# A change to a kernel

A Trainium2 kernel in raw Bass. Each change is traced through the code before it is run; then its result is given, and at the end why.

## The inputs

From the reference program:

~~~python
D_MODEL = 1024
BATCH = 1
SEQ = 512
DEPTH = 2
CHUNK = 64
N_MIXERS = 2
N_A = (DEPTH + 1) // 2
N_B = DEPTH // 2
N_HEADS_A = 16
HEAD_DIM_A = D_MODEL // N_HEADS_A
Q_BLOCK = 128
D_RNN = D_MODEL
N_BLOCKS_B = 8
BLOCK_B = D_RNN // N_BLOCKS_B
CONV_B = 4
LRU_C = 8.0
D_FF = 2816
CONV_F = 3
D_PLE = 256
LN_EPS = 1e-5
ALPHA = (2.0 * DEPTH) ** 0.25
BETA = (8.0 * DEPTH) ** -0.25
kernel_name = "fox_rglru_deepnorm_convffn_hybrid"
~~~

The reference program's inputs, by name, type and shape:

~~~text
x: float32 [1, 512, 1024]
p: float32 [2, 1, 512, 256]
a_w_in: float32 [1, 1024, 3088]
a_b_f: float32 [1, 16]
a_w_out: float32 [1, 1024, 1024]
b_w_in: float32 [1, 1024, 2048]
b_conv_w: float32 [1, 4, 1024]
b_conv_b: float32 [1, 1024]
b_w_a: float32 [1, 8, 128, 128]
b_b_a: float32 [1, 8, 128]
b_w_i: float32 [1, 8, 128, 128]
b_b_i: float32 [1, 8, 128]
b_lam: float32 [1, 1024]
b_w_out: float32 [1, 1024, 1024]
f_w_up: float32 [2, 1024, 5632]
f_conv_w: float32 [2, 3, 5632]
f_conv_b: float32 [2, 5632]
f_w_down: float32 [2, 2816, 1024]
ln1_g: float32 [2, 1024]
ln1_b: float32 [2, 1024]
ln2_g: float32 [2, 1024]
ln2_b: float32 [2, 1024]
ple_w: float32 [2, 256, 1024]
ple_gate_w: float32 [2, 1024, 1024]
ple_gate_b: float32 [2, 1024]
~~~

## The kernel

This version passes the check below. Parts that the changes do not touch are left out, as marked.

~~~python
from contextlib import ExitStack
import concourse.bass as bass
from concourse import mybir
F32 = mybir.dt.float32
F32R = mybir.dt.float32r
BF16 = mybir.dt.bfloat16
ALU = mybir.AluOpType
ACT = mybir.ActivationFunctionType
AX_X = mybir.AxisListType.X
P = 128
SEQ = 512
D_MODEL = 1024
DEPTH = 2
HEADS = 16
HEAD_DIM = D_MODEL // HEADS
D_FF = 2816
D_PLE = 256
CONV_F = 3
CONV_B = 4
LN_EPS = 1e-5
ALPHA = (2.0 * DEPTH) ** 0.25
KT = D_MODEL // P
FT = D_FF // P
PAIRS = HEADS // 2
PLE_TILES = D_PLE // P
QT = SEQ // P
UNIT = KT * P
OUT_TOGETHER = 5
SHIFT_TILES = 3
SLOTS = 4
TURN_AT = 2
FIRST_AT = (1, 1, 4, 5, 6)
SECOND_AT = (0, 1, 3, 4, 5)
GATES_AT = (1, 4)
PARTS_AT = 4
PLE_AT = (1, 3)
EMB_READ = (0, 3, 5, 6, 7, 8, 8, 8, 8, 8)
MASKED = -3.0e38
LOG1P_TERMS = [1.0 / (2 * n + 1) for n in range(9)]
COLS = {}
def _columns():
    at = 0
    for layer in range(DEPTH):
        for name, n in (("ln1_g", KT), ("ln1_b", KT), ("ln2_g", KT), ("ln2_b", KT), ("gate_b", KT),
                        ("conv", 2 * FT * (CONV_F + 1))):
            COLS[name, layer] = at
            at += n
    for name, n in (("rg_conv", KT * (CONV_B + 1)), ("rg_ba", KT), ("rg_bi", KT), ("rg_lam", KT)):
        COLS[name] = at
        at += n
    return at
N_COLS = _columns()
class Phase:
    def __init__(self, slots, iters, widths, first, filled, lead):
        self.slots, self.iters, self.widths, self.first, self.filled, self.lead = (
            slots, iters, widths, first, filled, lead)
    def unit(self, i, r):
        return i * len(self.slots) + (self.first + r)
    def fills(self, i, r):
        s = self.slots[r]
        return i * self.slots.count(s) + (self.filled[s] + self.slots[:r + 1].count(s))
    def slot_free(self, i, r):
        return i * len(self.slots) + (self.first + r + 1 + SLOTS - self.lead[r])
    def done(self, i, r):
        return i * len(self.slots) + (self.first + r + 1 + SLOTS)
# ... lines 66 to 74 left out
    phases, first, last, filled = {}, 0, [-SLOTS] * SLOTS, [0] * SLOTS
    for name, slots, iters, widths in want:
        lead = [SLOTS] * len(slots)
        before, at = list(filled), first
# ... lines 79 to 87 left out
def hybrid_trunk_kernel(nc, xT, pT, w_square, w_down, w_forget, b_forget, w_lru, columns, outT):
    phases = plan()
    with ExitStack() as ctx:
        def sem(name):
            return ctx.enter_context(nc.semaphore(name))
        start = (nc.sbuf_base + 63) // 64 * 64
        size = 207 * 1024
        ctx.enter_context(nc.sbuf_tensor("arena", [P, size // 4], F32))
        at = [start]
        def place(name, shape, dt, where=None):
            n = 4 if dt != BF16 else 2
            for k in shape[1:]:
                n *= k
            n = (n + 63) // 64 * 64
            where = at if where is None else where
            t = nc.alloc_sbuf_tensor_at(name, shape, dt, offset=where[0])
            where[0] += n
            assert where[0] <= start + size, name
            return t
# ... lines 107 to 129 left out
        tmp = place("tmp", [P, 4, SEQ], F32)
# ... lines 131 to 174 left out
        a = [next_at]
        next_hi = place("next_hi", [P, KT, SEQ], F32R, a)
        next_lo = place("next_lo", [P, KT, SEQ], F32R, a)
        banks = [ctx.enter_context(nc.psum_tensor(f"bank{n}", [P, SEQ], F32)) for n in range(8)]
        c_dram = nc.dram_tensor("forget_rows", (HEADS, 2, SEQ), F32, kind="Internal").ap()
        unit_loaded = [sem(f"unit_loaded{s}") for s in range(SLOTS)]
        unit_split = sem("unit_split")
        unit_used = sem("unit_used")
        x_loaded = [sem(f"x_loaded{n}") for n in range(KT // 2)]
        fg_w_loaded, cols_loaded = sem("fg_w_loaded"), sem("cols_loaded")
        consts_set = sem("consts_set")
        x_hi_ready, x_lo_ready = sem("x_hi_ready"), sem("x_lo_ready")
        mix_hi_ready, mix_lo_ready = sem("mix_hi_ready"), sem("mix_lo_ready")
        fg_done, fg_chan, fg_turned, fg_abs, fg_exp, fg_steps, fg_summed, fg_rows = (
            sem(n) for n in ("fg_done", "fg_chan", "fg_turned", "fg_abs", "fg_exp", "fg_steps", "fg_summed",
                             "fg_rows"))
        fg_stored, row_loaded = sem("fg_stored"), sem("row_loaded")
        q_read, q_ready, kv_read, k_ready = sem("q_read"), sem("q_ready"), sem("kv_read"), sem("k_ready")
        vt_done, vt_read = sem("vt_done"), sem("vt_read")
        s_done, max_ready, exp_ready, probs_ready = (sem("s_done"), sem("max_ready"), sem("exp_ready"),
                                                     sem("probs_ready"))
        pt_done, pt_read, pv_done = sem("pt_done"), sem("pt_read"), sem("pv_done")
        o_read = sem("o_read")
        tile_read = {n: sem(f"{n}_read") for n in phases if n not in ("qkv", "rg")}
        part_sum, shift_done, shift_ready, parts_ready, sum_ready, mean_done, var_done, var_ready = (
            sem(n) for n in ("part_sum", "shift_done", "shift_ready", "parts_ready", "sum_ready", "mean_done",
                             "var_done", "var_ready"))
        dev_ready, diag_ready, spread_done, scaled = (
            sem(n) for n in ("dev_ready", "diag_ready", "spread_done", "scaled"))
        dist_ready, square_done = sem("dist_ready"), sem("square_done")
        conv_first, conv_done, gelu_done, h_ready, h_hi_ready, h_lo_ready = (
            sem(n) for n in ("conv_first", "conv_done", "gelu_done", "h_ready", "h_hi_ready", "h_lo_ready"))
        p_loaded, p_hi_ready, p_lo_ready, gated, emb_added = (
            sem(n) for n in ("p_loaded", "p_hi_ready", "p_lo_ready", "gated", "emb_added"))
        lru_w_loaded = [sem(f"lru_w_loaded{n}") for n in range(2)]
        lam_exp, lam_abs = sem("lam_exp"), sem("lam_abs")
        rg_first, rg_conv, rg_gates, rg_sig, rg_sqrt, rg_gelu, rg_y = (
            sem(n) for n in ("rg_first", "rg_conv", "rg_gates", "rg_sig", "rg_sqrt", "rg_gelu", "rg_y"))
        rg_x_read, rg_g_read, emb_done = sem("rg_x_read"), sem("rg_g_read"), sem("emb_done")
        stored = sem("stored")
        block = ctx.enter_context(nc.Block())
        def unit_start(widths, r):
            return sum(widths[:r % 3])
        def one(t, m):
            return t[:, m, :] if isinstance(m, int) else t[:, bass.ds(m, 1), :].rearrange("p a n -> p (a n)")
        def next_tiles(r):
            return ((), (0,), (1,), (2, 3))[r]
        @block.sync
        def _(sp):
            for n in range(KT // 4):
                sp.dma_start(x[:, 2 * n:2 * n + 2, :], xT[:, 2 * n:2 * n + 2, :]).then_inc(x_loaded[n], 16)
            square_first = [0]
            for name, ph in phases.items():
                base = square_first[0]
                n = len(ph.slots)
                with sp.Fori(0, ph.iters) as i:
                    for r, s in enumerate(ph.slots):
                        sp.wait_ge(unit_split, ph.slot_free(i, r))
                        w = ph.widths[r]
                        if name.startswith("down"):
                            c = unit_start(ph.widths, r)
                            src = w_down[bass.ds(i * (n // 3) + (int(name[-1]) * KT + r // 3), 1), :, c:c + w]
                        else:
                            src = w_square[bass.ds(i * n + (base + r), 1), :, :]
                        sp.dma_start(stage[:, s, 0:w],
                                     src.rearrange("a p n -> (a p) n")).then_inc(unit_loaded[s], 16)
                    if name == "rg":
                        for half in range(2):
                            sp.wait_ge(rg_gates, i * 2 + (half + 1))
                            sp.dma_start(w_ai[:, half, :], w_lru[bass.ds(i * 2 + half, 1), :, :]
                                         .rearrange("a p n -> (a p) n")).then_inc(lru_w_loaded[half], 16)
                if not name.startswith("down"):
                    square_first[0] += ph.iters * n
            for m in range(KT):
                sp.wait_ge(emb_added, 4 + KT + m + 1)
                sp.dma_start(outT[m], x[:, m, :]).then_inc(stored, 16)
            sp.wait_ge(stored, 16 * KT)
        @block.gpsimd
        def _(pool):
            pool.sem_inc(unit_split, SLOTS)
            pool.memset(waiter[:], 0.0)
            pool.memset(shift_of[:], 1.0 / (SHIFT_TILES * P))
            pool.memset(mean_of[:], 1.0 / D_MODEL)
            pool.memset(less_shift[:], -1.0 / P)
            pool.memset(ident[:], 1.0)
            pool.memset(ident_bf[:], 1.0)
            pool.memset(mask_bf[:], 0.0)
            pool.memset(up_to[:], 1.0)
            pool.drain()
            pool.memset(q_a[HEAD_DIM:HEAD_DIM + 2, :, :].bitcast(F32), 1.0)
            pool.drain()
            for m in (ident, ident_bf):
                pool.affine_select(out=m[:], in_=m[:], compare_op=ALU.is_equal, fill=0.0, base=0,
                                   pattern=[[-1, P]], channel_multiplier=1)
            pool.affine_select(out=up_to[:, 0:P], in_=up_to[:, 0:P], compare_op=ALU.is_ge, fill=0.0, base=0,
                               pattern=[[1, P]], channel_multiplier=-1)
            pool.affine_select(out=mask_bf[:], in_=mask_bf[:], compare_op=ALU.is_ge, fill=MASKED, base=0,
                               pattern=[[-1, P]], channel_multiplier=1)
            pool.drain()
            pool.sem_inc(consts_set, 1)
            for ph in phases.values():
                with pool.Fori(0, ph.iters) as i:
                    for r, s in enumerate(ph.slots):
                        w = ph.widths[r]
                        pool.wait_ge(unit_loaded[s], ph.fills(i, r) * 16)
                        pool.wait_ge(unit_used, ph.slot_free(i, r))
                        pool.tensor_tensor(waiter[:], waiter[:], waiter[:], ALU.mult)
                        pool.drain()
                        pool.tensor_scalar(w_hi[:, s, 0:w], stage[:, s, 0:w], 1.0, 0.0, ALU.mult, ALU.add)
                        pool.drain()
                        pool.tensor_tensor(w_lo[:, s, 0:w], stage[:, s, 0:w], w_hi[:, s, 0:w].bitcast(F32),
                                           ALU.subtract).then_inc(unit_split, 1)
        @block.tensor
        def _(pe):
            pe.sem_inc(unit_used, SLOTS)
            def unit_ready(ph, i, r):
                pe.wait_ge(unit_split, ph.done(i, r))
            def three(out, s, c, m_hi, m_lo, first, last):
                pe.matmul(out, w_hi[:, s, c:c + P], m_hi, start=first, stop=False)
                pe.matmul(out, w_hi[:, s, c:c + P], m_lo, start=False, stop=False)
                return pe.matmul(out, w_lo[:, s, c:c + P], m_hi, start=False, stop=last)
            def whole_tile(ph, i, r, bank, hi, lo, beside={}):
                unit_ready(ph, i, r)
                for k in range(KT):
                    if k - 1 in beside:
                        beside[k - 1]()
                    mm = three(banks[bank][:], ph.slots[r], k * P, hi[:, k, :], lo[:, k, :], k == 0, k == KT - 1)
                mm.then_inc(unit_used, 1)
            def norm_shift(n):
                pe.wait_ge(part_sum, n + 1)
                pe.matmul(banks[6][:], shift_of[:], part_total[:], start=True, stop=True).then_inc(shift_done, 1)
            def token_sums(c, src, weights, start, stop):
                for t in range(QT):
                    mm = pe.matmul(banks[6][:, c + t:c + t + 1], src[:, t * P:(t + 1) * P], weights,
                                   start=start and t == 0, stop=stop, skip_group_check=True)
                return mm
            def norm_parts(n, step):
                if step == 0:
                    pe.wait_ge(parts_ready, n + 1)
                    pe.matmul(banks[7][:], mean_of[:], total[:], start=True, stop=False)
                    token_sums(0, shift, less_shift[:], True, False)
                if step == 1:
                    token_sums(0, total, mean_of[:, 0:1], False, False)
                if step == 2:
                    token_sums(QT, squares, mean_of[:, 0:1], False, False)
            def norm_sums(n):
                pe.wait_ge(sum_ready, n + 1)
                pe.matmul(banks[7][:], mean_of[:], x[:, KT - 1, :], start=False, stop=True).then_inc(mean_done, 1)
                token_sums(0, x[:, KT - 1, :], mean_of[:, 0:1], False, True)
                pe.wait_ge(square_done, (n + 1) * KT)
                token_sums(QT, dist[:, (KT - 1) % 2, :], mean_of[:, 0:1], False, True).then_inc(var_done, 1)
            def norm_spread(n):
                for t in range(QT):
                    pe.wait_ge(diag_ready, n * QT + t + 1)
                    mm = pe.matmul(banks[6][:, t * P:(t + 1) * P], mean_of[:], dist[:, 0, t * P:(t + 1) * P],
                                   start=True, stop=True, skip_group_check=True)
                mm.then_inc(spread_done, 1)
# ... lines 332 to 337 left out
            def turn_forget():
                pe.wait_ge(consts_set, 1)
                pe.wait_ge(fg_chan, 1)
                for t in range(QT):
                    mm = pe.transpose(banks[6][:, t * HEADS:(t + 1) * HEADS], z_chan[:, t * P:(t + 1) * P],
                                      ident[0:HEADS, 0:HEADS])
                mm.then_inc(fg_turned, 1)
            def sum_forget():
                pe.wait_ge(fg_steps, 1)
                for t in range(QT):
                    mm = pe.matmul(banks[7][0:HEADS, t * P:SEQ], fg[:, 5, t * HEADS:(t + 1) * HEADS],
                                   up_to[:, 0:SEQ - t * P], start=(t == 0), stop=(t == QT - 1),
                                   skip_group_check=True)
                mm.then_inc(fg_summed, 1)
            qkv = phases["qkv"]
            S_AT = [(3, 384), (4, 0), (3, 0), (2, 0)]
            def project(j, r, bank, beside={}):
                whole_tile(qkv, j, r, bank, x_hi, x_lo, beside)
# ... lines 356 to 371 left out
            PT_AT = [(5, 0), (6, 0), (5, 0), (5, 256)]
            def turn_probs(j, h, step):
                if step == 0:
                    pe.wait_ge(probs_ready, j * 2 + (h + 1))
                pe.wait_ge(pt_read, j * 6 + (h * 3 + max(step, 1)))
                for kt in ((0,), (1,), (2, 3))[step]:
                    bank, c = PT_AT[kt]
                    for t in range(kt, QT):
                        a0 = (t * (t + 1) // 2 + kt) * P
                        mm = pe.transpose(banks[bank][:, c + (t - kt) * P:c + (t - kt + 1) * P],
                                          probs[:, h, a0:a0 + P], ident[:])
                mm.then_inc(pt_done, 1)
            def sum_values(j, h, tiles):
                if h == 0 and tiles[0] == 0:
                    pe.wait_ge(vt_read, j + 1)
                for kt in tiles:
                    w, c0 = (QT - kt) * P, sum(QT - t for t in range(kt)) * P
                    pe.wait_ge(pt_read, j * 6 + (h * 3 + min(kt, 2) + 2))
                    mm = pe.matmul(banks[7][h * HEAD_DIM:(h + 1) * HEAD_DIM, kt * P:SEQ],
                                   v_tok[:, kt, h * HEAD_DIM:(h + 1) * HEAD_DIM], probs_t[:, c0:c0 + w],
                                   start=(kt == 0), stop=(kt == QT - 1), skip_group_check=True)
                if tiles[-1] == QT - 1:
                    mm.then_inc(pv_done, 1)
            def turn_values(j):
                pe.wait_ge(kv_read, j * 2 + 2)
                pe.wait_ge(o_read, j + 1)
                for t in range(QT):
                    mm = pe.transpose(banks[7][:, t * P:(t + 1) * P], v_chan[:, t * P:(t + 1) * P], ident[:])
                mm.then_inc(vt_done, 1)
            def head(j, h, at):
                steps = (lambda: turn_probs(j, h, 0), lambda: turn_probs(j, h, 1),
                         lambda: turn_probs(j, h, 2), lambda: sum_values(j, h, (0, 1)),
                         lambda: sum_values(j, h, (2, 3)))
                beside = {}
                for k, step in zip(at, steps):
                    beside.setdefault(k, []).append(step)
                return {k: (lambda todo=todo: [step() for step in todo]) for k, todo in beside.items()}
            pe.wait_ge(x_lo_ready, KT)
            project(0, 0, 0, {1: turn_forget})
            project(0, 1, 1, {3: sum_forget})
# ... lines 412 to 421 left out
            EARLY_OUT = [(k, r) for r in range(3) for k in range(KT - 1)]
            def early_out(r, beside):
                unit_ready(phases["out0"], 0, r)
                for k, _ in EARLY_OUT[:KT - 1]:
                    if r == 0:
                        pe.wait_ge(mix_lo_ready, k + 1)
                    three(banks[r][:], phases["out0"].slots[r], k * P, mix_hi[:, k, :], mix_lo[:, k, :],
                          k == 0, False)
                    if k in beside:
                        beside[k]()
# ... lines 432 to 438 left out
            def square_phase(name, hi, lo, hi_ready, lo_ready, count, together, wide, between=None,
# ... lines 440 to 446 left out
                for k, r, part in steps:
                    if (k, r) in started:
                        continue
                    if k == 0 and part == high:
                        unit_ready(ph, 0, r)
                        pe.wait_ge(tile_read[name], r + 1)
                        if bank_free is not None:
                            bank_free(r)
                    if (k, part) not in waited:
                        waited.add((k, part))
                        pe.wait_ge(hi_ready if part == high else lo_ready, count + k + 1)
                    s, c = ph.slots[r], k * P
                    if part == high:
# ... lines 460 to 467 left out
                with pe.Fori(1, ph.iters) as i:
                    for r in range(4):
                        pe.wait_ge(tile_read[name], i * 4 + (r + 1))
                        whole_tile(ph, i, r, r, hi, lo, beside_last if r == 3 else {})
            def down_tile(name, layer, i, half, beside={}):
                ph = phases[name]
                pe.wait_ge(tile_read[name], i * 2 + (half + 1))
                k = 0
                for part in range(3):
# ... lines 477 to 487 left out
            def down_rounds(name, layer, a, b):
                with pe.Fori(a, b) as i:
                    for half in range(2):
                        down_tile(name, layer, i, half)
            def ple_tiles(name, layer, a, b):
                ph = phases[name]
                for m in range(a, b):
                    r, c = m // 4, m % 4
                    if c == 0:
                        unit_ready(ph, 0, r)
                    pe.wait_ge(p_lo_ready, (layer + 1) * 2)
                    if m >= 4:
                        pe.wait_ge(tile_read[name], m - 3)
                    for k in range(PLE_TILES):
                        mm = three(banks[2 + m % 4][:], ph.slots[r], (c * 2 + k) * P, p_hi[:, k, :], p_lo[:, k, :],
# ... lines 503 to 507 left out
                if b == KT:
                    pe.wait_ge(tile_read[name], KT - 2)
            def rest_of_layer(layer):
                square_phase(f"out{layer}", mix_hi, mix_lo, mix_hi_ready, mix_lo_ready, layer * KT,
                             OUT_TOGETHER, 4, lambda: norm_shift(2 * layer),
                             rg_bank_free if layer else None, () if layer else EARLY_OUT,
                             {PARTS_AT + step: (lambda step=step: norm_parts(2 * layer, step)) for step in range(3)})
                norm_sums(2 * layer)
                norm_spread(2 * layer)
                square_phase(f"up{layer}", x_hi, x_lo, x_hi_ready, x_lo_ready, (layer * 3 + 1) * KT, KT, 3)
                pe.wait_ge(tile_read[f"up{layer}"], 4 + 2 * FT - 2)
                down_rounds(f"down{layer}", layer, 0, KT // 4)
                norm_shift(2 * layer + 1)
                down_rounds(f"down{layer}", layer, KT // 4, KT // 2 - 1)
                down_tile(f"down{layer}", layer, KT // 2 - 1, 0)
                down_tile(f"down{layer}", layer, KT // 2 - 1, 1,
                          {2 * KT - 4 + 2 * step: (lambda step=step: norm_parts(2 * layer + 1, step))
                           for step in range(3)})
                ple_tiles(f"ple{layer}", layer, 0, PLE_AT[0])
                norm_sums(2 * layer + 1)
                ple_tiles(f"ple{layer}", layer, PLE_AT[0], PLE_AT[1])
                norm_spread(2 * layer + 1)
                ple_tiles(f"ple{layer}", layer, PLE_AT[1], KT)
                square_phase(f"gate{layer}", x_hi, x_lo, x_hi_ready, x_lo_ready, (layer * 3 + 2) * KT, KT, 3)
            def rg_bank_free(r):
                pe.wait_ge((rg_x_read, rg_g_read)[r // 2], KT + 1 + r % 2)
# ... lines 534 to 536 left out
            def rg_gate_products(i, half):
                pe.wait_ge(rg_conv, i * 2 + (half + 1))
                pe.wait_ge(lru_w_loaded[half], (i + 1) * 16)
                pe.wait_ge(rg_sig, i * 2 + (half + 1))
                pe.matmul(banks[4 + half * 2][:], w_ai[:, half, 0:P], conv_x[:, half, :], start=True, stop=True)
                pe.matmul(banks[5 + half * 2][:], w_ai[:, half, P:2 * P], conv_x[:, half, :], start=True,
                          stop=True).then_inc(rg_gates, 1)
            def rg_round(i, first):
                for r in range(4):
                    if first:
                        pe.wait_ge(tile_read["gate0"], 4 + KT - 3 + r)
                    if r == 0 and first:
                        pe.wait_ge(x_lo_ready, 3 * KT + 1)
                    pe.wait_ge((rg_x_read, rg_g_read)[r // 2], i * 2 + (r % 2 + 1))
                    beside = {}
                    if first and r == 0:
                        beside = {k: (lambda k=k: pe.wait_ge(x_lo_ready, 3 * KT + k + 2)) for k in range(KT - 1)}
                    if r == 2:
                        beside = {GATES_AT[half]: (lambda half=half: rg_gate_products(i, half)) for half in range(2)}
# ... lines 556 to 561 left out
        def _(dve):
# ... lines 563 to 578 left out
            def norm_tile(n, m):
                xm = x[:, m, :]
                dve.tensor_tensor(dist[:, m % 2, :], xm, shift[:], ALU.subtract).then_inc(dist_ready, 1)
            def layer_norm(n, layer, g):
                def center(m):
                    dve.tensor_tensor(x[:, m, :], x[:, m, :], banks[7][:], ALU.subtract)
                dve.wait_ge(mean_done, n + 1)
                center(0)
                center(1)
                dve.wait_ge(var_done, n + 1)
                dve.tensor_copy(norm_stat[:, 0:QT], banks[6][:, 0:QT])
                dve.drain()
                dve.tensor_tensor(norm_stat[:, 0:QT], banks[6][:, 0:QT], norm_stat[:, 0:QT], ALU.mult)
                dve.drain()
                dve.tensor_tensor(norm_stat[:, QT:2 * QT], banks[6][:, QT:2 * QT], norm_stat[:, 0:QT],
                                  ALU.subtract).then_inc(var_ready, 1)
                dve.wait_ge(dev_ready, n + 1)
                dve.reciprocal(norm_stat[:, 0:QT], norm_stat[:, QT:2 * QT])
                dve.drain()
                for t in range(QT):
                    dve.tensor_scalar(dist[:, 0, t * P:(t + 1) * P], ident[:], norm_stat[:, t:t + 1],
                                      float(D_MODEL), ALU.mult, ALU.mult).then_inc(diag_ready, 1)
                center(2)
                center(3)
                dve.drain()
                dve.wait_ge(spread_done, n + 1)
                for m in range(KT + 1):
                    if m < KT:
                        c = COLS[g, layer] + m
                        dve.scalar_tensor_tensor(x[:, m, :], x[:, m, :], cols[:, c:c + 1], banks[6][:],
                                                 ALU.mult, ALU.mult).then_inc(scaled, 1)
                    if m > 0:
                        dve.wait_ge(x_hi_ready, (x_round[0] * KT) + m)
                        dve.tensor_tensor(x_lo[:, m - 1, :], x[:, m - 1, :], x_hi[:, m - 1, :].bitcast(F32),
                                          ALU.subtract).then_inc(x_lo_ready, 1)
                    if m + 4 < KT:
                        center(m + 4)
                    dve.drain()
                x_round[0] += 1
            x_round = [0]
            def residual_phase(name, n, per_round, units):
                ph = phases[name]
                def residual(i, r, add_from, add_to):
                    dve.wait_ge(unit_used, ph.done(i, (r + 1) * units - 1))
                    xm = x[:, bass.ds(i * per_round + r, 1), :].rearrange("p a n -> p (a n)") \
                        if not isinstance(i, int) else x[:, i * per_round + r, :]
                    dve.scalar_tensor_tensor(xm, xm, ALPHA, banks[r][:], ALU.mult,
                                             ALU.add).then_inc(tile_read[name], 1)
                    dve.drain()
                    if add_from is not None:
                        dve.tensor_tensor(add_to, add_from, xm, ALU.add)
                def add_square(m, first):
                    dve.wait_ge(square_done, n * KT + m + 1)
                    if first:
                        dve.tensor_copy(squares[:], dist[:, 0, :])
                    else:
                        dve.tensor_tensor(squares[:], squares[:], dist[:, m % 2, :], ALU.add)
                    dve.drain()
                tiles = [(m // per_round, m % per_round) for m in range(KT)]
                residual(*tiles[0], None, None)
                residual(*tiles[1], x[:, 0, :], part_total[:])
                residual(*tiles[2], part_total[:], part_total[:])
                dve.drain()
                dve.sem_inc(part_sum, 1)
                residual(*tiles[3], part_total[:], total[:])
                dve.wait_ge(shift_ready, n + 1)
                for m in range(KT):
                    if m == KT - 1:
                        add_square(m - 1, False)
                        dve.sem_inc(parts_ready, 1)
                        residual(*tiles[m], None, None)
                        dve.sem_inc(sum_ready, 1)
                    elif m >= 4:
                        residual(*tiles[m], total[:], total[:])
                    norm_tile(n, m)
                    if 0 < m < KT - 1:
                        add_square(m - 1, m == 1)
            for m in range(KT):
                dve.wait_ge(x_hi_ready, m + 1)
                dve.tensor_tensor(x_lo[:, m, :], x[:, m, :], x_hi[:, m, :].bitcast(F32),
                                  ALU.subtract).then_inc(x_lo_ready, 1)
            x_round[0] = 1
            dve.wait_ge(fg_done, 1)
            dve.tensor_scalar(z_chan[:], banks[5][0:HEADS, :], bf[:, 0:1], None, ALU.add).then_inc(fg_chan, 1)
            z, e, r0, r1, acc, minus_log = (fg[:, n, :] for n in range(6))
            dve.wait_ge(fg_turned, 1)
# ... lines 665 to 670 left out
            dve.drain()
            dve.scalar_tensor_tensor(minus_log, acc, 2.0, z, ALU.mult, ALU.add).then_inc(fg_steps, 1)
            lz, le, l0, l1, l2 = (lam4[:, n, :] for n in range(5))
            c = COLS["rg_lam"]
# ... lines 675 to 695 left out
            def keys_low(j):
                dve.wait_ge(kv_read, j * 2 + 1)
                for h in range(2):
                    dve.tensor_tensor(k_b[HEAD_DIM:P, h, :], banks[1][h * HEAD_DIM:(h + 1) * HEAD_DIM, :],
                                      k_a[0:HEAD_DIM, h, :].bitcast(F32), ALU.subtract)
                dve.drain()
                dve.sem_inc(k_ready, 1)
            def maxima(j, h):
                dve.wait_ge(s_done, j * 2 + (h + 1))
                for t, (bank, c) in ((3, (2, 0)), (2, (3, 0)), (0, (3, 384)), (1, (4, 0))):
                    mx = dve.tensor_reduce(stat[:, h, t:t + 1], banks[bank][:, c:c + (t + 1) * P], AX_X, ALU.max,
                                           negate=True)
                    mx.then_inc(max_ready, 1)
            def normalise(j, h):
                dve.wait_ge(exp_ready, j * 8 + (h * 4 + 5))
                dve.reciprocal(stat[:, h, 8:12], stat[:, h, 4:8])
                dve.drain()
                for t in range(QT):
                    a0, w = t * (t + 1) // 2 * P, (t + 1) * P
                    nm = dve.tensor_scalar(probs[:, h, a0:a0 + w], probs[:, h, a0:a0 + w],
                                           stat[:, h, 8 + t:9 + t], None, ALU.mult)
                dve.drain()
                dve.sem_inc(probs_ready, 1)
            def mixed(j):
                dve.wait_ge(mix_hi_ready, j + 1)
                lo = mix_lo[:, bass.ds(j, 1), :].rearrange("p a n -> p (a n)")
                hi = mix_hi[:, bass.ds(j, 1), :].rearrange("p a n -> p (a n)")
                dve.tensor_tensor(lo, banks[7][:], hi.bitcast(F32), ALU.subtract)
                dve.drain()
                dve.sem_inc(mix_lo_ready, 1)
                dve.sem_inc(o_read, 1)
# ... lines 727 to 731 left out
            dve.tensor_tensor(c_rows[:, 1, :], banks[7][0:HEADS, :], c_rows[:, 0, :].bitcast(F32),
                              ALU.subtract).then_inc(fg_rows, 1)
            keys_low(0)
            dve.wait_ge(lam_exp, 1)
# ... lines 736 to 755 left out
            def conv_ffn(layer):
                name = f"up{layer}"
                base = COLS["conv", layer]
                with dve.Fori(0, FT // 2) as i:
                    for half in range(2):
                        for part in (1, 0):
                            r = half * 2 + part
                            c = (i * 4 + r) * (CONV_F + 1) + base
                            t = tmp[:, r, :]
                            dve.wait_ge(conv_first, layer * 2 * FT + i * 4 + (half * 2 + (2 - part)))
                            dve.scalar_tensor_tensor(t[:, 1:SEQ], banks[r][:, 0:SEQ - 1], cols[:, bass.ds(c + 1, 1)],
                                                     t[:, 1:SEQ], ALU.mult, ALU.add)
                            dve.drain()
                            dve.scalar_tensor_tensor(t[:, 2:SEQ], banks[r][:, 0:SEQ - 2], cols[:, bass.ds(c, 1)],
                                                     t[:, 2:SEQ], ALU.mult, ALU.add).then_inc(conv_done, 1)
                            dve.wait_ge(conv_done, layer * 2 * FT + i * 4 + (half * 2 + (2 - part)))
                        dve.sem_inc(tile_read[name], 2)
                        n = layer * FT + i * 2 + (half + 1)
                        dve.wait_ge(gelu_done, n)
                        dve.tensor_tensor(tmp[:, half * 2, :], tmp[:, half * 2, :], tmp[:, half * 2 + 1, :],
                                          ALU.mult).then_inc(h_ready, 1)
                        dve.wait_ge(h_hi_ready, n)
                        lo = h_lo[:, bass.ds(i * 2 + half, 1), :].rearrange("p a n -> p (a n)")
                        hi = h_hi[:, bass.ds(i * 2 + half, 1), :].rearrange("p a n -> p (a n)")
                        dve.tensor_tensor(lo, tmp[:, half * 2, :], hi.bitcast(F32), ALU.subtract)\
                            .then_inc(h_lo_ready, 1)
            def embed(layer):
                for k in range(PLE_TILES):
                    dve.wait_ge(p_hi_ready, layer * 2 + k + 1)
                    dve.tensor_tensor(p_lo[:, k, :], p_in[:, k, :], p_hi[:, k, :].bitcast(F32),
                                      ALU.subtract).then_inc(p_lo_ready, 1)
            def gate(layer):
                last = layer == DEPTH - 1
                with dve.Fori(0, 2) as i:
                    for r in range(4):
                        m = i * 4 + r
                        xm = x[:, bass.ds(m, 1), :].rearrange("p a n -> p (a n)")
                        dve.wait_ge(gated, i * 4 + (layer * KT + r + 1))
                        dve.tensor_tensor(tmp[:, r, :], tmp[:, r, :],
                                          emb[:, bass.ds(m, 1), :].rearrange("p a n -> p (a n)"), ALU.mult)
                        dve.drain()
                        dve.tensor_tensor(xm, xm, tmp[:, r, :], ALU.add).then_inc(emb_added, 1)
                        dve.drain()
                        if not last:
                            for m in next_tiles(r):
                                dve.wait_ge(x_hi_ready, i * 4 + (x_round[0] * KT + m + 1))
                                dve.tensor_tensor(one(next_lo, i * 4 + m), one(x, i * 4 + m),
                                                  one(next_hi, i * 4 + m).bitcast(F32),
                                                  ALU.subtract).then_inc(x_lo_ready, 1)
                x_round[0] += not last
            def rest_of_layer(layer):
                residual_phase(f"out{layer}", 2 * layer, 4, 1)
                dve.sem_inc(tile_read[f"up{layer}"], 4)
                layer_norm(2 * layer, layer, "ln1_g")
                dve.sem_inc(tile_read[f"down{layer}"], 2)
                conv_ffn(layer)
                embed(layer)
                residual_phase(f"down{layer}", 2 * layer + 1, 2, 3)
                layer_norm(2 * layer + 1, layer, "ln2_g")
                gate(layer)
            dve.sem_inc(h_lo_ready, 2)
            dve.sem_inc(rg_x_read, 2)
            dve.sem_inc(emb_added, 4)
            for layer in range(DEPTH):
                dve.sem_inc(tile_read[f"out{layer}"], 4)
            rest_of_layer(0)
            def rg_convolve(i, half):
                c = (i * 2 + half) * (CONV_B + 1) + COLS["rg_conv"]
                dve.wait_ge(rg_first, i * 2 + (half + 1))
                for lag in range(1, CONV_B):
                    dve.scalar_tensor_tensor(conv_x[:, half, lag:SEQ], banks[half][:, 0:SEQ - lag],
                                             cols[:, bass.ds(c + (CONV_B - 1 - lag), 1)],
                                             conv_x[:, half, lag:SEQ], ALU.mult, ALU.add)
                    dve.drain()
                dve.sem_inc(rg_x_read, 1)
                dve.sem_inc(rg_conv, 1)
            def rg_input(i, half):
                dve.wait_ge(rg_sig, i * 2 + (half + 3))
                dve.tensor_tensor(gate_i[:, half, :], gate_i[:, half, :], conv_x[:, half, :], ALU.mult)
            def rg_scan(i, half):
                dve.wait_ge(rg_sqrt, i * 2 + (half + 1))
                dve.scalar_tensor_tensor(drive[:], decay[:, half, :], 1.0, half_t[:, half, :], ALU.add, ALU.mult)
                dve.drain()
                dve.tensor_tensor(drive[:], drive[:], gate_i[:, half, :], ALU.mult)
                dve.drain()
                dve.tensor_tensor_scan(state[:, half, :], decay[:, half, :], drive[:], 0.0, ALU.mult, ALU.add)
                dve.drain()
            def rg_output(i, half):
                dve.wait_ge(rg_gelu, i * 2 + (half + 1))
                dve.tensor_tensor(state[:, half, :], state[:, half, :], gelu_g[:, half, :],
                                  ALU.mult).then_inc(rg_y, 1)
            def rg_low(i, half):
                dve.wait_ge(mix_hi_ready, i * 2 + (half + 1 + KT))
                m = i * 2 + half
                dve.tensor_tensor(one(mix_lo, m), state[:, half, :], one(mix_hi, m).bitcast(F32),
                                  ALU.subtract).then_inc(mix_lo_ready, 1)
            with dve.Fori(0, KT // 2) as i:
                for step in (rg_convolve, rg_input, rg_scan, rg_output, rg_low):
# ... lines 854 to 857 left out
        def _(act):
            def norm_squares(n):
                act.wait_ge(shift_done, n + 1)
                act.copy(shift[:], banks[6][:]).then_inc(shift_ready, 1)
                for m in range(KT):
                    act.wait_ge(dist_ready, n * KT + m + 1)
                    act.activation(dist[:, m % 2, :], dist[:, m % 2, :], ACT.Square).then_inc(square_done, 1)
            def layer_norm(n, layer, b, beside=None):
                act.wait_ge(var_ready, n + 1)
                act.activation(norm_stat[:, QT:2 * QT], norm_stat[:, QT:2 * QT], ACT.Sqrt,
                               bias=LN_EPS).then_inc(dev_ready, 1)
                if beside is not None:
                    beside(-1)
                for m in range(KT):
                    c = COLS[b, layer] + m
                    act.wait_ge(scaled, n * KT + m + 1)
                    act.activation(x_hi[:, m, :], x[:, m, :], ACT.Identity, bias=cols[:, c:c + 1])
                    act.activation(x[:, m, :], x[:, m, :], ACT.Identity,
                                   bias=cols[:, c:c + 1]).then_inc(x_hi_ready, 1)
                    if beside is not None:
                        beside(m)
# ... lines 879 to 883 left out
            for m in range(KT):
                if m % 2 == 0:
                    act.wait_ge(x_loaded[m // 2], 16)
                act.copy(x_hi[:, m, :], x[:, m, :]).then_inc(x_hi_ready, 1)
            act.wait_ge(fg_abs, 1)
            act.activation(fg[:, 1, :], fg[:, 1, :], ACT.Exp, scale=-1.0).then_inc(fg_exp, 1)
# ... lines 890 to 895 left out
            def keys(j, scored):
                act.wait_ge(unit_used, phases["qkv"].done(j, 1))
                if scored:
                    act.wait_ge(s_done, j * 2)
                act.dma_start(k_a[HEAD_DIM:HEAD_DIM + 2, :, :].bitcast(F32),
                              c_dram.rearrange("(j h) s n -> j s h n", h=2)[bass.ds(j, 1), :, :, :]
                              .rearrange("a s h n -> (a s) h n")).then_inc(row_loaded, 16)
                for to in (k_a, k_b):
                    for h in range(2):
                        act.copy(to[0:HEAD_DIM, h, :], banks[1][h * HEAD_DIM:(h + 1) * HEAD_DIM, :])
                act.drain()
                act.sem_inc(kv_read, 1)
            def values(j, turned):
                act.wait_ge(unit_used, phases["qkv"].done(j, 2))
                if turned:
                    act.wait_ge(vt_done, j)
                act.copy(v_chan[:], banks[0][:]).then_inc(kv_read, 1)
            def token_values(j):
                act.wait_ge(vt_done, j + 1)
                act.copy(v_tok[:].rearrange("p t c -> p (t c)"), banks[7][:]).then_inc(vt_read, 1)
            def exponentials(j, h, weighed):
                if weighed:
                    act.wait_ge(pt_done, j * 6 - (3 - h * 3))
                for n, (t, (bank, c)) in enumerate(((3, (2, 0)), (2, (3, 0)), (0, (3, 384)), (1, (4, 0)))):
                    act.wait_ge(max_ready, j * 8 + (h * 4 + max(n + 1, 3 if n in (1, 2) else 0)))
                    a0, w = t * (t + 1) // 2 * P, (t + 1) * P
                    act.activation(probs[:, h, a0:a0 + w], banks[bank][:, c:c + w], ACT.Exp,
                                   bias=stat[:, h, t:t + 1], accum_out=stat[:, h, 4 + t:5 + t])
                    act.drain()
                    act.sem_inc(exp_ready, 1)
            def turned_probs(j, h, weighed):
                for step, (bank, a0, w) in enumerate(((5, 0, 512), (6, 512, 384), (5, 896, 384))):
                    act.wait_ge(pt_done, j * 6 + (h * 3 + step + 1))
                    if step == 0 and weighed:
                        act.wait_ge(pv_done, j * 2 + h)
                    act.copy(probs_t[:, a0:a0 + w], banks[bank][:, 0:w]).then_inc(pt_read, 1)
            def outputs(j):
                act.wait_ge(pv_done, j * 2 + 2)
                act.copy(mix_hi[:, bass.ds(j, 1), :].rearrange("p a n -> p (a n)"), banks[7][:])\
                    .then_inc(mix_hi_ready, 1)
            def attend(j, j_next, project_it, first):
                exponentials(j, 0, not first)
                token_values(j)
                exponentials(j, 1, not first)
                turned_probs(j, 0, not first)
                if project_it:
                    keys(j_next, True)
                turned_probs(j, 1, True)
                outputs(j)
                if project_it:
                    values(j_next, True)
# ... lines 947 to 954 left out
            def conv_ffn(layer):
                name = f"up{layer}"
                base = COLS["conv", layer]
                with act.Fori(0, FT // 2) as i:
                    for half in range(2):
                        act.wait_ge(unit_used, phases[name].done(i, half * 2 + 1))
                        act.wait_ge(h_lo_ready, i * 2 + (layer * FT + half + 1))
                        for part in (1, 0):
                            r = half * 2 + part
                            c = (i * 4 + r) * (CONV_F + 1) + base
                            act.activation(tmp[:, r, :], banks[r][:], ACT.Identity, bias=cols[:, bass.ds(c + 3, 1)],
                                           scale=cols[:, bass.ds(c + 2, 1)]).then_inc(conv_first, 1)
                        act.wait_ge(conv_done, i * 4 + (layer * 2 * FT + half * 2 + 1))
                        act.activation(tmp[:, half * 2 + 1, :], tmp[:, half * 2 + 1, :],
                                       ACT.Gelu_apprx_tanh).then_inc(gelu_done, 1)
                        act.wait_ge(h_ready, i * 2 + (layer * FT + half + 1))
                        act.copy(h_hi[:, bass.ds(i * 2 + half, 1), :].rearrange("p a n -> p (a n)"),
                                 tmp[:, half * 2, :]).then_inc(h_hi_ready, 1)
            def embedding_input(layer):
                act.wait_ge(unit_used, phases[f"up{layer}"].done(2 * FT // 4 - 1, 3))
                act.wait_ge(h_lo_ready, layer * FT + 2 + FT)
                act.dma_start(p_in[:], pT[layer]).then_inc(p_loaded, 16)
                act.wait_ge(p_loaded, 16 * (layer + 1))
                for k in range(PLE_TILES):
                    act.copy(p_hi[:, k, :], p_in[:, k, :]).then_inc(p_hi_ready, 1)
            def embedding(layer, a, b):
                for m in range(a, b):
                    act.wait_ge(emb_done, layer * KT + m + 1)
                    act.copy(emb[:, m, :], banks[2 + m % 4][:]).then_inc(tile_read[f"ple{layer}"], 1)
            def gate(layer):
                name = f"gate{layer}"
                with act.Fori(0, 2) as i:
                    for r in range(4):
                        act.wait_ge(unit_used, phases[name].done(i, r))
                        act.wait_ge(emb_added, i * 4 + (layer * KT + r + 1))
                        act.activation(tmp[:, r, :], banks[r][:], ACT.Sigmoid,
                                       bias=cols[:, bass.ds(i * 4 + (COLS["gate_b", layer] + r), 1)])\
                            .then_inc(gated, 1)
                        act.drain()
                        act.sem_inc(tile_read[name], 1)
                        if layer < DEPTH - 1:
                            for m in next_tiles(r):
                                act.wait_ge(emb_added, i * 4 + (4 + layer * KT + m + 1))
                                act.copy(one(next_hi, i * 4 + m), one(x, i * 4 + m)).then_inc(x_hi_ready, 1)
            def rest_of_layer(layer):
                norm_squares(2 * layer)
                layer_norm(2 * layer, layer, "ln1_b")
                conv_ffn(layer)
                embedding_input(layer)
                norm_squares(2 * layer + 1)
                act.sem_inc(tile_read[f"gate{layer}"], 4)
                layer_norm(2 * layer + 1, layer, "ln2_b",
                           lambda m: embedding(layer, EMB_READ[m + 1], EMB_READ[m + 2]))
                gate(layer)
            act.sem_inc(rg_sig, 2)
            act.sem_inc(rg_g_read, 2)
            rest_of_layer(0)
            act.wait_ge(lam_abs, 2)
            rg = phases["rg"]
            def col(c):
                return cols[:, c:c + 1] if isinstance(c, int) else cols[:, bass.ds(c, 1)]
            def rg_blocks(i, reused):
                if reused:
                    act.wait_ge(rg_y, i * 2)
                for half in range(2):
# ... lines 1020 to 1023 left out
                for half in range(2):
                    m = i * 2 + half
                    act.wait_ge(rg_gates, m + 3)
                    act.activation(gate_r[:, half, :], banks[4 + half * 2][:], ACT.Sigmoid,
                                   bias=col(m + COLS["rg_ba"]))
                    act.activation(gate_i[:, half, :], banks[5 + half * 2][:], ACT.Sigmoid,
                                   bias=col(m + COLS["rg_bi"]))
                    act.drain()
# ... lines 1032 to 1044 left out
                for half in range(2):
                    act.wait_ge(rg_y, i * 2 + (half + 1))
                    act.copy(one(mix_hi, i * 2 + half), state[:, half, :]).then_inc(mix_hi_ready, 1)
            rg_blocks(0, False)
            with act.Fori(1, rg.iters) as i:
                rg_blocks(i, True)
            rest_of_layer(1)
def _tiles(w):
    k, n = w.shape[0] // P, w.shape[1] // P
    return w.reshape(k, P, n, P).transpose(2, 1, 0, 3).reshape(n, P, k * P)
def _per_channel(v):
    return v.reshape(-1, P).T
def kernel(**inputs):
# ... lines 1058 to 1064 left out
    def rest(layer):
        up = _tiles(g["f_w_up"][layer])
        out = [up[half * FT + j] for j in range(FT) for half in range(2)]
        ple = _tiles(g["ple_w"][layer])
        out += [np.concatenate([ple[4 * n + c] for c in range(4)], axis=1) for n in range(2)]
        return out + list(_tiles(g["ple_gate_w"][layer]))
# ... lines 1071 to 1075 left out
    for layer in range(DEPTH):
# ... lines 1077 to 1097 left out
    ins = [nc.dram_tensor(n, a.shape, F32, kind="ExternalInput").ap() for n, a in arrays.items()]
    out = nc.dram_tensor("outT", (KT, P, SEQ), F32, kind="ExternalOutput").ap()
# ... lines 1100 to 1103 left out
~~~

## The check

Each version is built for the chip and then run in the instruction-level simulator with its race detector on. The run must end, and the outputs must be finite and agree with the reference within bounds. A version can fail by a data race, a semaphore race, a deadlock, NaN or inf, wrong values, a read of memory that it has not written, or a refusal by the build. The simulator fills memory that was never written with NaN and refuses most reads of bytes that still belong to an earlier tile.

## Change 1, to the kernel above

~~~diff
--- before.py
+++ after.py
@@ -204,8 +204,8 @@
         dist_ready, square_done = sem("dist_ready"), sem("square_done")
         conv_first, conv_done, gelu_done, h_ready, h_hi_ready, h_lo_ready = (
             sem(n) for n in ("conv_first", "conv_done", "gelu_done", "h_ready", "h_hi_ready", "h_lo_ready"))
-        p_loaded, p_hi_ready, p_lo_ready, gated, emb_added = (
-            sem(n) for n in ("p_loaded", "p_hi_ready", "p_lo_ready", "gated", "emb_added"))
+        p_loaded, p_hi_ready, p_lo_ready, gated, emb_added, x_kept = (
+            sem(n) for n in ("p_loaded", "p_hi_ready", "p_lo_ready", "gated", "emb_added", "x_kept"))
         lru_w_loaded = [sem(f"lru_w_loaded{n}") for n in range(2)]
         lam_exp, lam_abs = sem("lam_exp"), sem("lam_abs")
         rg_first, rg_conv, rg_gates, rg_sig, rg_sqrt, rg_gelu, rg_y = (
@@ -217,8 +217,6 @@
             return sum(widths[:r % 3])
         def one(t, m):
             return t[:, m, :] if isinstance(m, int) else t[:, bass.ds(m, 1), :].rearrange("p a n -> p (a n)")
-        def next_tiles(r):
-            return ((), (0,), (1,), (2, 3))[r]
         @block.sync
         def _(sp):
             for n in range(KT // 4):
@@ -246,7 +244,7 @@
                 if not name.startswith("down"):
                     square_first[0] += ph.iters * n
             for m in range(KT):
-                sp.wait_ge(emb_added, 4 + KT + m + 1)
+                sp.wait_ge(emb_added, KT + m + 1)
                 sp.dma_start(outT[m], x[:, m, :]).then_inc(stored, 16)
             sp.wait_ge(stored, 16 * KT)
         @block.gpsimd
@@ -785,23 +783,26 @@
                     dve.tensor_tensor(p_lo[:, k, :], p_in[:, k, :], p_hi[:, k, :].bitcast(F32),
                                       ALU.subtract).then_inc(p_lo_ready, 1)
             def gate(layer):
+                name = f"gate{layer}"
                 last = layer == DEPTH - 1
                 with dve.Fori(0, 2) as i:
                     for r in range(4):
                         m = i * 4 + r
                         xm = x[:, bass.ds(m, 1), :].rearrange("p a n -> p (a n)")
+                        gate_bank = banks[r][:]
                         dve.wait_ge(gated, i * 4 + (layer * KT + r + 1))
-                        dve.tensor_tensor(tmp[:, r, :], tmp[:, r, :],
+                        dve.tensor_tensor(gate_bank, gate_bank,
                                           emb[:, bass.ds(m, 1), :].rearrange("p a n -> p (a n)"), ALU.mult)
                         dve.drain()
-                        dve.tensor_tensor(xm, xm, tmp[:, r, :], ALU.add).then_inc(emb_added, 1)
+                        dve.tensor_tensor(xm if last else gate_bank, gate_bank, xm, ALU.add).then_inc(emb_added, 1)
+                        if not last:
+                            dve.wait_ge(x_hi_ready, i * 4 + (x_round[0] * KT + r + 1))
+                            dve.tensor_tensor(one(next_lo, m), gate_bank, one(next_hi, m).bitcast(F32),
+                                              ALU.subtract).then_inc(x_lo_ready, 1)
                         dve.drain()
                         if not last:
-                            for m in next_tiles(r):
-                                dve.wait_ge(x_hi_ready, i * 4 + (x_round[0] * KT + m + 1))
-                                dve.tensor_tensor(one(next_lo, i * 4 + m), one(x, i * 4 + m),
-                                                  one(next_hi, i * 4 + m).bitcast(F32),
-                                                  ALU.subtract).then_inc(x_lo_ready, 1)
+                            dve.wait_ge(x_kept, i * 4 + (r + 1))
+                        dve.sem_inc(tile_read[name], 1)
                 x_round[0] += not last
             def rest_of_layer(layer):
                 residual_phase(f"out{layer}", 2 * layer, 4, 1)
@@ -815,7 +816,6 @@
                 gate(layer)
             dve.sem_inc(h_lo_ready, 2)
             dve.sem_inc(rg_x_read, 2)
-            dve.sem_inc(emb_added, 4)
             for layer in range(DEPTH):
                 dve.sem_inc(tile_read[f"out{layer}"], 4)
             rest_of_layer(0)
@@ -986,16 +986,13 @@
                 with act.Fori(0, 2) as i:
                     for r in range(4):
                         act.wait_ge(unit_used, phases[name].done(i, r))
-                        act.wait_ge(emb_added, i * 4 + (layer * KT + r + 1))
-                        act.activation(tmp[:, r, :], banks[r][:], ACT.Sigmoid,
+                        act.activation(banks[r][:], banks[r][:], ACT.Sigmoid,
                                        bias=cols[:, bass.ds(i * 4 + (COLS["gate_b", layer] + r), 1)])\
                             .then_inc(gated, 1)
-                        act.drain()
-                        act.sem_inc(tile_read[name], 1)
                         if layer < DEPTH - 1:
-                            for m in next_tiles(r):
-                                act.wait_ge(emb_added, i * 4 + (4 + layer * KT + m + 1))
-                                act.copy(one(next_hi, i * 4 + m), one(x, i * 4 + m)).then_inc(x_hi_ready, 1)
+                            act.wait_ge(emb_added, i * 4 + (layer * KT + r + 1))
+                            act.copy(one(next_hi, i * 4 + r), banks[r][:]).then_inc(x_hi_ready, 1)
+                            act.copy(one(x, i * 4 + r), banks[r][:]).then_inc(x_kept, 1)
             def rest_of_layer(layer):
                 norm_squares(2 * layer)
                 layer_norm(2 * layer, layer, "ln1_b")
~~~

### Trace

1. The hunks in order.
 - Semaphores: `x_kept` is added beside `emb_added`.
 - `next_tiles` is removed; it was used only in the two `gate` functions.
 - Sync: the output wait becomes `emb_added >= KT + m + 1`, without the 4.
 - Vector `gate`: the product is formed in place in `banks[r]`. The sum goes to `banks[r]` for layer 0 and to `x` for layer 1. `next_lo` comes from `banks[r]`, and the engine now waits on `x_kept` and increments `tile_read[name]`.
 - Vector start: `dve.sem_inc(emb_added, 4)` is removed.
 - Scalar `gate`: the sigmoid is written in place in `banks[r]` and its `emb_added` wait, drain and `tile_read` increment go. For layer 0 it copies `banks[r]` to `next_hi` and then to `x`.

2. Do the `emb_added` counts agree with the removed 4? Layer 0 adds 8 and layer 1 adds 8, with no seed. Scalar waits `i * 4 + (layer * KT + r + 1)` only for layer 0: first 1, middle (i=1, r=0) 5, last 8. Each equals the Vector add of that tile. Sync waits 9 for m=0 and 16 for m=7, which are the layer 1 additions to `x[:, 0]` and `x[:, 7]`. Those adds carry `.then_inc(emb_added, 1)` themselves, so the store follows completed writes. The counts hold.

3. Does the removed scalar wait leave `tmp` unguarded? The new `gate` does not touch `tmp`, and the wait protected only its reuse. The sigmoid's new target is `banks[r]`, filled by the TensorE and awaited through `unit_used >= done(i, r)`. Nothing is left open there.

4. Can `tile_read["gate0"]` be met by the wrong increments now that two engines raise it? Scalar seeds 4 with `act.sem_inc(tile_read[f"gate{layer}"], 4)`. TensorE takes tile r of round 0 at `r + 1`, at most 4. A Vector increment comes after `gated`, which follows a matmul that already waited for at least 1, so the whole seed is there first. In round 1 the printed wait is `i * 4 + (r + 1)`: 5, 6, 7, 8, matched by the round 0 Vector increments in r order. `rg_round` waits `4 + KT - 3 + r`, that is 9 for r=0 and 12 for r=3, the round 1 increments of the same banks. The order is sound.

5. Is a bank free when that increment comes? For layer 0 the vector stream waits `x_kept >= i * 4 + (r + 1)` before it, so both scalar reads of the bank are complete. The vector read has a `dve.drain()` before the increment. For layer 1 the last bank read is the add into `xm`, followed by that drain. TensorE cannot overwrite a bank still in use.

6. The `x_hi_ready` count: `x_round[0]` is 1 after the start and 3 after the two norms of layer 0. The waits are 24 + 1 for the first tile, 24 + 5 at i=1, r=0, and 24 + 8 for the last. Scalar made 8 increments at the start and 8 in each of two norms, 24 in all, then one per tile. `x_lo_ready` still gets 8, so `rg_round`'s `3 * KT + 1` and the following values up to `3 * KT + 8` are reachable.

7. Are the new operands legal? The product reads one PSUM tensor and one SBUF tensor (`emb`) and writes fp32 PSUM. The sum has `gate_bank` and `xm`, again one from PSUM. The subtraction has `gate_bank` and `next_hi`. The Trainium skill's PSUM page allows a VectorE instruction at most one PSUM tensor input, and asks for 4-byte writes; both hold. The scalar operations read and write fp32 there too. A dependent pair product to sum on the Vector queue has a drain between.

8. Does any wait form a cycle? For tile 0: Scalar sigmoid, `gated`; Vector product and sum, `emb_added`; Scalar first copy, `x_hi_ready`, second copy, `x_kept`; Vector subtraction, then `x_kept`, `tile_read`. The second copy is not waiting on Vector, so Vector's `x_kept` wait is always met. Scalar does not reach tile 1 before the copies of tile 0, and nothing of tile 0 needs tile 1. No cycle in the printed lines.

9. Who touches bank r after the sum? Scalar issues:
 `act.copy(one(next_hi, i * 4 + r), banks[r][:]).then_inc(x_hi_ready, 1)`
 `act.copy(one(x, i * 4 + r), banks[r][:]).then_inc(x_kept, 1)`
 Vector issues `dve.wait_ge(x_hi_ready, ...)` and then a `tensor_tensor` reading `gate_bank`. For i=0, r=0 the value 25 arrives as the first copy completes. That releases the vector subtraction, a read of 512 columns of bank 0 on all 128 partitions. The second scalar copy is next on its queue and has no wait, so it reads the same 512 columns of bank 0, on the same partitions, at the same time.

10. Is there an edge between those two reads? The `x_kept` wait comes after the subtraction on the Vector queue, so it does not hold the subtraction back. The second copy waits for nothing beyond `emb_added >= 1`, already met before the first copy. Neither direction is ordered. The bytes are only read, but this is PSUM: the skill's PSUM page says two engines on one bank and quadrant at once collide, ScalarE read against VectorE read included, and that the hardware does not arbitrate. The rest of the kernel separates such reads: `exponentials` waits for three maxima before either tile of bank 3, so that both vector reads of that bank are finished.

11. Does it recur? At i=1, r=0 bank 0 is read by the second copy and by the subtraction after value 29; the last is bank 3 after value 32. All eight tiles of layer 0 have the pair. Layer 1 has neither copy.

12. The remaining places. `x` tile m is read by the vector sum before `emb_added`, and written by Scalar after it; later vector readers stand behind `x_kept`. The gate matmuls read `x_hi` and `x_lo`, not `x`. `next_hi` of tile 0 is now written before the sigmoid of tile 1; its overlay is partly left out, so nothing is concluded from it. The left-out parts of `square_phase` and `rg_blocks` do not carry the two instructions of step 9.

13. Weighing: counts, operands, values and progress all hold on the printed lines. One fault remains, and it stands on every schedule where the two released instructions run: the second scalar copy and the vector subtraction access one PSUM bank with nothing ordering them. The forecast is a bank conflict in the gate phase of layer 0, at its first tile, reported as a data race; the residual doubt is whether the detector counts two reads.

Verdict before the run: it fails with a data race (chance of passing: 13 in 100).

### Result

The version failed with a data race.

~~~text
PsumBankConflict: PSUM bank conflict (core 0): DVE READ(bank0) and the earlier Activation READ(bank0) both use PSUM bank 0, partitions 0-31, and nothing orders them: the earlier instruction is Activation instruction #346 and engine DVE is only synchronized with Activation instructions through #345.
Prior Instruction I-6452 : ACT TensorCopy out=[dt.float32@x_49_set:R[Activation_tmp_6453][[4096, 128], [1, 512]]] in=[dt.float32@bank0_set:[[512, 128], [1, 512]]]  update:S[x_kept]++1
Current Instruction I-5258 : DVE TensorTensor out=[dt.float32r@next_lo_103_set:R[DVE_tmp_5261][[4096, 128], [1, 512]]] in=[dt.float32@bank0_set:[[512, 128], [1, 512]], dt.float32@next_hi_102_set:R[DVE_tmp_5259][[4096, 128], [1, 512]]] op=AluOpType.subtract  update:S[x_lo_ready]++1
~~~

## Trying a fix

Steps 9 and 10 found this fault. Activation #346, incrementing `x_kept`, is the second copy into `x`; the DVE subtraction is synchronized only through #345, the `next_hi` copy. Both read bank 0. A repair can put the existing `x_kept` wait before the subtraction.

~~~diff
--- before.py
+++ after.py
@@ -798,9 +798,8 @@
                         if not last:
                             dve.wait_ge(x_hi_ready, i * 4 + (x_round[0] * KT + r + 1))
+                            dve.wait_ge(x_kept, i * 4 + (r + 1))
                             dve.tensor_tensor(one(next_lo, m), gate_bank, one(next_hi, m).bitcast(F32),
                                               ALU.subtract).then_inc(x_lo_ready, 1)
                         dve.drain()
-                        if not last:
-                            dve.wait_ge(x_kept, i * 4 + (r + 1))
                         dve.sem_inc(tile_read[name], 1)
                 x_round[0] += not last
~~~

The subtraction now follows both scalar reads, at `x_kept` 1 for the first tile and 8 for the last. The second copy needs nothing from the subtraction, so no cycle arises. The drain still precedes `tile_read`, and no count or space changes. The remaining risk is the partly hidden overlay of `next_hi` and `next_lo`, which are now written earlier, or another fault that the bank conflict hid. Both look unlikely. Chance of passing: 88 in 100.

The patched version passed the check.

The pass confirms that the `x_kept` wait before the subtraction orders the two reads on all eight tiles, and that no second fault was hidden on the simulated run; the patched version was not run on a chip. The patch cures the fault and keeps the change whole. It gives up the overlap of the second copy with the subtraction. The forecast's word on the overlay of `next_hi` and `next_lo` rested on left-out lines.

## Why change 1 failed

The rule is the PSUM page's in the Trainium skill: two engines on one bank and quadrant at once collide, a ScalarE read with a VectorE read included. Before the change only the sigmoid read the gate's bank; the product and the sum lived in `tmp` and `x`, in SBUF, where a ScalarE read and a VectorE read need no order. Where the reads overlap, a chip raises the error and mostly returns wrong data; the chip was not run.

The trace in hindsight. Steps 9 and 10 decided it. Recounted, the waits hold: `emb_added` 1 to 8 on Scalar and 9 to 16 on Sync, `x_hi_ready` 25 to 32, `tile_read["gate0"]` 9 to 12 in `rg_round`. The result settles the doubt left in step 13: the detector does count two reads of one bank. Step 12 left the `next_hi` overlay open because its lines are partly left out; the patched version ran through it with nothing reported. The failing run stopped at bank 0, so the recurrence of step 11 was not seen there; it follows from the code, and the moved wait covers every tile.

To carry over. When an intermediate is moved from SBUF to a PSUM bank, list every access to that bank on each engine and check that something orders each cross-engine pair that shares a 32-partition quadrant of it, reads against reads included; a wait placed after the read does not order it.
